# A change to a kernel

A Trainium2 kernel in raw Bass. Each change is traced through the code before it is run; then its result is given, and at the end why.

## The inputs

From the reference program:

~~~python
D_MODEL = 2048
BATCH = 1
SEQ = 256
DEPTH = 1
CHUNK = 64
CONV_WIDTH = D_MODEL
CONV_K = 3
SSM_WIDTH = D_MODEL // 2
SSM_GROUP = 16
SSM_GROUPS = SSM_WIDTH // SSM_GROUP
SSM_STATE = 64
DT_MIN = 0.001
DT_MAX = 0.1
RMS_EPS = 1e-6
_SIZES = (CONV_WIDTH, CONV_WIDTH, CONV_WIDTH, CONV_WIDTH,
          SSM_WIDTH, SSM_WIDTH,
          D_MODEL, D_MODEL)
N_IN = int(sum(_SIZES))
SPLITS = tuple(int(s) for s in np.cumsum(_SIZES)[:-1])
HEAD_DIM = 64
ATTN_WIDTH = D_MODEL // 2
RWKV_WIDTH = D_MODEL - ATTN_WIDTH
N_ATTN_HEADS = ATTN_WIDTH // HEAD_DIM
N_RWKV_HEADS = RWKV_WIDTH // HEAD_DIM
DILATED_PATTERNS = ((128, 1), (512, 4), (2048, 16))
REL_BUCKETS = 32
REL_MAX_DIST = 2048
RWKV_DECAY_RANK = max(32, int(round(1.8 * RWKV_WIDTH ** 0.5 / 32)) * 32)
RWKV_A_RANK = max(32, int(round(1.8 * RWKV_WIDTH ** 0.5 / 32)) * 32)
RWKV_GATE_RANK = max(32, int(round(0.6 * RWKV_WIDTH ** 0.8 / 32)) * 32)
IN_COLS = 3 * ATTN_WIDTH + RWKV_COLS
GN_EPS = 64e-5
def setup_inputs(seed=0):
    out = dict(first_inputs(seed))
    for name, value in second_inputs(seed + 1).items():
        if name != "x":
            out[name + "_2"] = value
    return out
def setup_inputs(seed=0):
    import zlib
    import numpy as np
    out = dict(_drawn_inputs(seed))
    spreads = {}
    factors = {'norm_g': 4.303,
     'a_re': 64.0,
     'a_im': 64.0,
     'log_dt': 64.0,
     'b_re': 64.0,
     'b_im': 64.0,
     'c_re': 64.0,
     'c_im': 64.0,
     'b_glu': 64.0,
     'rwkv_w_up_2': 2.884,
     'rwkv_a0_2': 3.196,
     'rwkv_k_k_2': 28.604,
     'rwkv_ln_w_2': 2.88,
     'rwkv_ln_b_2': 7.432}
    for name, (base, spread) in spreads.items():
        noise = np.random.default_rng([zlib.crc32(name.encode()), seed]).standard_normal(out[name].shape)
        drawn = base * np.exp(spread * noise) if base else spread * noise
        out[name] = __import__('jax').numpy.asarray(drawn.astype(out[name].dtype))
    for name, factor in factors.items():
        out[name] = (out[name] * factor).astype(out[name].dtype)
    return out
~~~

## The kernel

This version passes the check below. Parts that the changes do not touch are left out, as marked.

~~~python
import math
from contextlib import ExitStack
import numpy as np
import concourse.bass as bass
# ... lines 5 to 10 stand in the diff
P = 128
L = 256
D = 2048
KB = D // P
SSM = 1024
SB = SSM // P
STATE_TILES = 64 * 64 // P
TPB = STATE_TILES // SB
EPS = 1e-6
FFN = 5632
FB = FFN // P
HEADS = 16
PAIRS = HEADS // 2
CH = 64
NCH = L // CH
INV = 16
DECAY_SCALE = math.exp(-0.5)
GN_EPS = 64e-5
ATTN_SCALE = 64 ** -0.5
ROUND = 1.5 * 2.0 ** 23
TWO_PI = 2 * math.pi
SIN_SCALE = 6.283185
PI_A = 6.28125
PI_B = 0.0019350051879882812
PI_C = TWO_PI - PI_A - PI_B
U = 1024
RING = 4
STREAM = [("u", 8, 16), ("zb", 8, 16), ("conv", 64, 160), ("gb", 16, 32), ("outa", 16, 32), ("glu", 8, 8),
          ("outb", 16, 16), ("wo", 16, 32), ("lora", 3, 6), ("rkv", 24, 48), ("qkv", 0, 48),
          ("wouta", 0, 16), ("woutb", 16, 16), ("ffn", 88, 176), ("down", 16, 96)]
UNIT0, BLOCK0 = {}, {}
_u = _b = 0
for _n, _blk, _units in STREAM:
    UNIT0[_n], BLOCK0[_n] = _u, _b
    _u += _units
    _b += _blk
UNITS_MAIN = UNIT0["down"]
UNITS = _u
PCOLS = {}
_c = 0
for _n, _w in [("norm_g", 16), ("conv0", 16), ("conv1", 16), ("conv2", 16), ("final_g", 16),
               ("norm1", 16), ("norm2", 16), ("final2", 16), ("b_glu", 8), ("d_skip", 8),
               ("mix_rkv", 24), ("mix_lo", 3), ("w0", 8), ("a0", 8), ("k_k", 8), ("k_a", 8),
               ("r_k", 8), ("ln_w", 8), ("ln_b", 8), ("a_re", 32), ("a_im", 32), ("log_dt", 32)]:
    PCOLS[_n] = (_c, _w)
    _c += _w
NPAR = _c
CCOLS = {}
# ... lines 59 to 65 stand in the diff
class At:
    def __init__(self, c, m=0, i=None):
        self.c, self.m, self.i = c, m, i
    def __add__(self, k):
        return At(self.c + k, self.m, self.i)
    def v(self, k=0):
        return self.c + k if self.i is None else self.i * self.m + (self.c + k)
    def turns(self, ring, k=0):
        assert self.m % ring == 0
        n = self.c // ring + k
        return n if self.i is None else self.i * (self.m // ring) + n
class Links:
    def __init__(self, eng, sem):
        self.eng, self.sem, self.base, self.k, self.per, self.i = eng, sem, 0, 0, 0, None
    def __call__(self, ins):
        self.k += 1
        ins.then_inc(self.sem, 1)
        self.wait()
    def wait(self):
        n = self.base + self.k
        self.eng.wait_ge(self.sem, n if self.i is None else self.i * self.per + n)
    def loop(self, i, per, start=0):
        self.turned = self.base + self.k
        self.base, self.k, self.i, self.per = self.turned - per * start, 0, i, per
    def done(self, turns):
        assert self.k == self.per, f"the loop's body has {self.k} links"
        self.base, self.k, self.i = self.turned + self.per * turns, 0, None
def hybrid_kernel(nc, wmain, wdown, bst_dram, cst_dram, par_dram, const_dram, x_dram, lora_dram,
                  gup_dram, bias_dram, out_dram):
    ctx = ExitStack()
    with ctx:
        base = -(-nc.sbuf_base // 64) * 64
        ctx.enter_context(nc.sbuf_tensor("arena", [P, nc.sbuf_usable_end // 4 - base // 4 - 32], F32))
        K = 1024
        def at(name, offset, shape, dtype=F32):
            return nc.alloc_sbuf_tensor_at(name, [P, *shape], dtype, offset=base + offset)
        def sem(name):
            return ctx.enter_context(nc.semaphore(name))
        raw = at("w_raw", 0, [RING, U])
        whi = at("w_hi", 16 * K, [RING, U], F32R)
        wlo = at("w_lo", 32 * K, [RING, U], F32R)
# ... lines 107 to 112 stand in the diff
        acc = at("acc", small + 2 * K, [2, L])
        tz = at("tz", small + 4 * K, [2, L])
        gt = at("gt", small + 6 * K, [2, L])
        f = at("f_val", small + 8 * K, [2, L])
        tmp = at("tmp", small + 10 * K, [2, L])
        sq = at("sq", small + 12 * K, [2, L])
        gg = at("gg", small + 14 * K, [KB])
        phi = at("phi", small + 14 * K + 64, [STATE_TILES])
        rho = at("rho", small + 14 * K + 192, [STATE_TILES])
        work = small + 14 * K + 320
        def wk(name, kb, shape, dtype=F32):
            assert base + work + kb * K + 4 * int(np.prod(shape)) <= nc.sbuf_usable_end, name
            return at(name, work + int(kb * K), shape, dtype)
        def hilo(name, kb, blocks):
            t = wk(name, kb, [2, blocks, L], F32R)
            return t, t[:, 0, :, :], t[:, 1, :, :]
        xs, xh, xl = hilo("xs", 0, KB)
        yas, yah, yal = hilo("yas", 32, KB)
        ug = at("u_then_gelu", 48 * K, [SB, L])
        szb = at("silu_zb", 56 * K, [SB, L])
        sga = wk("gate_a", 64, [KB, L])
        sqx = wk("sqx", 64, [KB, L])
        sgb = wk("sig_gb", 80, [KB, L])
        vbuf = tz[:, 0, :]
        convv = sq[:, 0, :]
        convc = wk("conv_cgv", 119, [L + 2])
        ones0, eps0 = gt[:, 0, 0:P], gt[:, 1, 0:1]
        cosi = wk("cos_t", 80, [TPB, L])
        sini = wk("sin_t", 84, [TPB, L])
        turn = wk("turns", 88, [TPB, L])
        frac = wk("turn_frac", 92, [TPB, L])
        bstage, ustage = wk("b_stage", 96, [2, P]), wk("u_stage", 97, [L])
        m1, m2, whole_turns = wk("m1", 100, [2, L]), wk("m2", 102, [2, L]), wk("whole_turns", 100, [TPB, L])
        gs = [wk("g_scan", 104, [2, L]), acc]
        o1, o2 = turn[:, 0:2, :], turn[:, 2:4, :]
        hs = wk("h_state", 106, [2, 2, L])
        cstage = wk("c_stage", 110, [TPB, 2, 32])
        cp = wk("c_prime", 111, [SB, TPB, 2, 32])
        craw = wk("c_raw", 32, [2, STATE_TILES, 32])
        cw = wk("c_work", 40, [2, STATE_TILES, 32])
        sv = {n: wk("s_" + n, 48 + i / 8, [STATE_TILES]) for i, n in enumerate(
            ["dt", "theta", "kk", "t0", "t1", "t2", "abs", "sin", "cos", "er", "den", "lr", "li",
             "kre", "kim", "nkim"])}
        ybs, ybh, ybl = hilo("ybs", 0, SB)
        yos, yoh, yol = hilo("yos", 48, SB)
        ms, mh, ml = hilo("ms", 0, KB)
        ns, nh, nl = hilo("ns", 32, KB)
        lora = wk("lora_up", 88, [1024])
        zs = wk("z_shift", 92, [L + 2])
        lo = wk("lora_lo", 94, [L])
        sgl = sq
        zr = wk("rkv", 64, [24, L])
        qkv = wk("qkv", 88, [6, L])
        aa = wk("a_gate", 0, [8, L])
        sw = wk("sig_w", 8, [8, L])
        abr = wk("ar_hat", 16, [2, 8, L])
        ba, br = abr[:, 0, :, :], abr[:, 1, :, :]
        bb = wk("b_hat", 112, [8, L])
        rs, en = wk("kk_root", 96, [8, L]), wk("e_neg", 104, [8, L])
        kr, rr, vr = zr[:, 0:8, :], zr[:, 8:16, :], zr[:, 16:24, :]
        pc = at("chunk_decay", small + 8 * K + 256, [8, NCH])
        gup = wk("g_up", 112, [2, 1024])
        bkc = wk("bk_chunk", 32, [8, 2, CH])
        ga, *grs = (wk(n, o, [2, 8, CH]) for n, o in (("g_a", 88), ("g_r_even", 36), ("g_r_odd", 92)))
        st = wk("stack", 48, [8, 2, CH])
        bkt = wk("bk_tokens", 52, [8, P])
        mat = {n: wk("m_" + n, o, [8, CH]) for n, o in [
            ("n", 96), ("f", 98), ("nt", 40), ("w", 42), ("n2", 44), ("n2t", 46), ("n4", 56),
            ("n4t", 58), ("md", 60)]}
        xv = at("x_chunk", small + 6 * K, [8, CH])
        state = wk("state", 62, [8, CH])
        gnt = wk("gn_tmp", 32, [8, L])
        gsb = wk("out_gate", 48, [8, L])
        vt = wk("v_tok", 100, [2, P])
        pt = wk("p_t", 97, [2, 384])
        biasb = at("bias", small + 2 * K, [2, 2, 384])
        eb = wk("e_val", 94, [2, 384])
        mxs = at("row_max", small + 8 * K, [2, 2, 2, 4])
        x3s, x3h, x3l = hilo("x3s", 0, KB)
        atth, attl = wk("att_h", 0, [8, L], F32R), wk("att_l", 101, [8, L], F32R)
        rwh, rwl = wk("rwkv_h", 40, [8, L], F32R), wk("rwkv_l", 56, [8, L], F32R)
        acts, ah, al = hilo("act", 32, FB)
        main = ctx.enter_context(nc.psum_tensor("ps_main", [P, 4, 512], F32))
        aux = ctx.enter_context(nc.psum_tensor("ps_aux", [P, 4, 512], F32))
        def par_c(name, j):
            c, w = PCOLS[name]
            if isinstance(j, int):
                return par[:, c + j:c + j + 1]
            return par[:, bass.ds(j + c, 1)]
        def cst(name):
            c, w = CCOLS[name]
            return const[:, c:c + w]
        w_loaded = [sem(f"w_loaded{s}") for s in range(RING)]
        hi_ready, lo_ready, unit_used = sem("hi_ready"), sem("lo_ready"), sem("unit_used")
        bank_free = [sem(f"bank_free{b}") for b in range(4)]
        x_loaded = [sem(f"x_loaded{c}") for c in range(4)]
        par_loaded, const_loaded, c_loaded = sem("par_loaded"), sem("const_loaded"), sem("c_loaded")
        dve_link, act_link, pool_link = sem("dve_link"), sem("act_link"), sem("pool_link")
        xsq_ready, acc_ready, ssq_ready, root_ready = sem("xsq_ready"), sem("acc_ready"), sem("ssq_ready"), sem("root_ready")
        xg_ready, xn_ready, xhi_ready, xs_ready = sem("xg_ready"), sem("xn_ready"), sem("xhi_ready"), sem("xs_ready")
        u_staged, ones_ready, c_prime, ga_copied, ga_sig = sem("u_staged"), sem("ones_ready"), sem("c_prime"), sem("ga_copied"), sem("ga_sig")
        ybh_ready, f_ready, mh_ready, x_again = sem("ybh_ready"), sem("f_ready"), sem("mh_ready"), sem("x_again")
        in_ready = sem("in_ready")
        rstd_ready, rstd2_ready = sem("rstd_ready"), sem("rstd2_ready")
        gate_out = sem("gate_out")
        s_act, s_dve = sem("scan_par_act"), sem("scan_par_dve")
        scan_const = sem("scan_const")
        b_loaded, c_staged, turns_ready, frac_ready, trig_ready = (
            sem("b_loaded"), sem("c_staged"), sem("turns_ready"), sem("frac_ready"), sem("trig_ready"))
        bu_ready, bu_used, h_ready, h_used, y_used = sem("bu_ready"), sem("bu_used"), sem("h_ready"), sem("h_used"), sem("y_used")
        gs_ready = sem("gs_ready")
        ya_ready, gelu_ready, yb_ready, glu_out, yo_ready, m_ready = (
            sem("ya_ready"), sem("gelu_ready"), sem("yb_ready"), sem("glu_out"), sem("yo_ready"), sem("m_ready"))
        res_ready, sq_ready = sem("res_ready"), sem("sq_ready")
        out_stored = sem("out_stored")
        norm_sum, norm_root, ms_ready = sem("norm_sum"), sem("norm_root"), sem("ms_ready")
        lora_loaded, gup_loaded = sem("lora_loaded"), sem("gup_loaded")
        lo_shifted, lo_act, up_mm, up_act = sem("lo_shifted"), sem("lo_act"), sem("up_mm"), sem("up_act")
        affine_par, act_log, rkv_out, kk_ready, kk_clamped, kk_root, kk_unit = (
            sem(n) for n in ("affine_par", "act_log", "rkv_out", "kk_ready", "kk_clamped", "kk_root", "kk_unit"))
        affine_ready, decay_sum, decay_excl, decay_exp, rk_ready, bonus_ready, head_mm = (
            sem(n) for n in ("affine_ready", "decay_sum", "decay_excl", "decay_exp", "rk_ready", "bonus_ready", "head_mm"))
        staged, core_mm, core_act, core_dve = sem("staged"), sem("core_mm"), sem("core_act"), sem("core_dve")
        core_pre, core_start = sem("core_pre"), sem("core_start")
        fin_mm, fin_act, fin_dve, gu_mm = sem("fin_mm"), sem("fin_act"), sem("fin_dve"), sem("gu_mm")
        gate_sb = sem("gate_sb")
        bias_loaded = [sem("bias_loaded0"), sem("bias_loaded1")]
        bias_ready, sc_mm, vt_mm, vt_sb, e_ready, max_ready, p_ready, pn_ready, pt_mm, pt_sb, o_mm, att_ready = (
            sem(n) for n in ("bias_ready", "sc_mm", "vt_mm", "vt_sb", "e_ready", "max_ready", "p_ready",
                             "pn_ready", "pt_mm", "pt_sb", "o_mm", "att_ready"))
        rwkv_ready, act_ready = sem("rwkv_ready"), sem("act_ready")
        out_ready = sem("out_ready")
        qk_free, bonus_out = [sem("qk_free0"), sem("qk_free1")], sem("bonus_out")
        wa_free, x3h_ready = [sem("wa_free0"), sem("wa_free1")], sem("x3h_ready")
        def down_width(u):
            return U if u < 5 else U // 2
        def hrow(h):
            return slice(64 * h, 64 * h + 64)
        GO = 1
        SCAN_BU, SCAN_IN, SCAN_Y = (0, 3), (0, 1, 4, 5), (5, 9)
        KINDS = ("za", "v", "cg", "bg", "ga") * 2
        def conv_bank(p):
            return p - p // 5
        PIECES = ((0, 2), (2, 4), (4, 8), (8, 12), (12, 16))
        MM = {n: k + 1 for k, n in enumerate(
            ["n2", "n2t", "vt", "n4", "n4t", "w2", "n8", "w4", "bkt", "w8", "x", "qt", "q", "md", "q2", "g0", "g1",
             "g2", "mt", "n", "sa", "y", "s"])}
        DV = {n: k + 1 for k, n in enumerate(
            ["n2t", "n4t", "w2", "w4", "w8", "qt", "t1", "gm0", "g1", "gm1", "sa", "nf", "w1", "y", "s"])}
        AC = {n: k + 1 for k, n in enumerate(["n2", "vt", "n4", "n8", "bkt", "x", "q", "md", "q2", "mt"])}
        MM_NEXT, DV_NEXT = ("g0", "g2", "n", "s"), ("gm0", "gm1", "nf", "w1", "s")
        A, B, C = [aux[:, 0], aux[:, 1]], [aux[:, 2], aux[:, 3]], [main[:, 2], main[:, 3]]
        OUT = {"n2": A, "n2t": C, "vt": B, "n4": A, "n4t": C, "w2": B, "n8": A, "w4": C, "bkt": B, "w8": A, "x": C,
               "qt": B, "q": A, "md": C, "q2": B, "g1": C, "mt": A, "n": C, "sa": B, "y": A}
        G0, G2, S = aux[:, 0:2, :], aux[:, 2:4, :], aux[:, 2, :]
        PART = (4, 4, 4, 2, 2)
        def steps(names, left_out, name, last):
            order = list(names)
            k, n = order.index(name), 1
            while last and k - n >= 0 and order[k - n] in left_out:
                n += 1
            return n
        block = ctx.enter_context(nc.Block())
        @block.sync
        def _(sp):
            for c in (0, 2):
                sp.dma_start(x[:, 4 * c:4 * c + 4, :], x_dram[:, 4 * c:4 * c + 4, :]).then_inc(x_loaded[c], 16)
            sp.wait_ge(x_loaded[0], 16)
            for s in range(RING):
                sp.dma_start(raw[:, s, :], wmain[s]).then_inc(w_loaded[s], 16)
# ... lines 283 to 306 left out
        def _(pool):
# ... lines 308 to 363 left out
            link.done(SB - 1)
# ... lines 365 to 372 left out
            def add_count(i, s):
                pool.wait_ge(bias_loaded[s], i * 16 + 16)
                nc.gpsimd.tensor_tensor(biasb[:, s, :, :], biasb[:, s, :, :],
                                        cst("lncount").unsqueeze(1).to_broadcast([P, 2, 384]), ALU.add)\
# ... lines 377 to 393 left out
        def _(act):
# ... lines 395 to 433 left out
            for b in range(8):
# ... lines 435 to 441 left out
                if b == 2:
# ... lines 443 to 447 left out
                    nc.scalar.activation(sv["cos"][:, :], sv["abs"][:, :], ACT.Sin, scale=-SIN_SCALE,
                                         bias=cst("halfpi")).then_inc(s_act, 1)
# ... lines 450 to 459 left out
            def angles(i):
                c, _ = CCOLS["iota"]
# ... lines 462 to 465 left out
            def trig(i):
# ... lines 467 to 470 left out
                nc.scalar.activation(cosi[:, :, :], cosi[:, :, :], ACT.Sin, scale=-SIN_SCALE,
                                     bias=cst("halfpi")).then_inc(trig_ready, 1)
            n0, g0 = UNIT0["conv"], BLOCK0["conv"]
            def conv(i, i0, last=False):
                for p, kind in enumerate(KINDS):
# ... lines 476 to 495 left out
                    elif kind == "ga":
# ... lines 497 to 509 left out
            links.done(SB - 1)
# ... lines 511 to 555 left out
            def root(src, dst, scale, eps="eps"):
                nc.scalar.activation(dst, src, ACT.Sqrt, bias=cst(eps), scale=scale).then_inc(norm_root, 1)
# ... lines 558 to 573 left out
            for b in range(24):
# ... lines 575 to 586 left out
                if b in (9, 10):
                    act.wait_ge(up_act, 8)
                    act.wait_ge(affine_par, 1)
                    for j in range(4 * b - 36, 4 * b - 32):
                        ins = nc.scalar.activation(ba[:, j, :], aa[:, j, :], ACT.Identity, bias=gg[:, j:j + 1],
                                                   scale=par_c("k_a", j))
                    ins.then_inc(affine_ready, 1)
                if b == 11:
                    act.wait_ge(decay_sum, 1)
                    nc.scalar.activation(en[:, :, :], br[:, :, :], ACT.Exp, scale=DECAY_SCALE).then_inc(decay_exp, 1)
                if b == 12:
                    act.wait_ge(decay_excl, 1)
                    nc.scalar.activation(br[:, :, :], br[:, :, :], ACT.Exp, scale=-DECAY_SCALE).then_inc(decay_exp, 1)
# ... lines 600 to 653 left out
            def core(i, last):
                def copy(name, dst):
                    act.wait_ge(core_mm, i * len(MM) + MM[name] + GO)
                    for h in range(2):
                        ins = nc.scalar.activation(dst[hrow(h), :, :].rearrange("p j n -> p (j n)"),
                                                   OUT[name][h][hrow(h), :], ACT.Copy)
# ... lines 660 to 664 left out
                for h in range(2):
                    ins = nc.scalar.activation(st[hrow(1 - h), :, h, :], OUT["vt"][h][hrow(1 - h), :]
                                               .rearrange("p (j n) -> p j n", n=CH), ACT.Copy)
# ... lines 668 to 672 left out
                for h in range(2):
                    ins = nc.scalar.activation(bkt[:, 4 * h:4 * h + 4, :].rearrange("p j n -> p (j n)"), OUT["bkt"][h], ACT.Copy)
# ... lines 675 to 695 left out
            for c in range(4):
                act.wait_ge(fin_mm, 4 + c + 1)
                nc.scalar.activation(four(gnt, c), aux[:, c, :], ACT.Ln, bias=cst("gneps"), scale=1.0 / 64)\
# ... lines 699 to 747 left out
        def _(dve):
# ... lines 749 to 909 left out
            link.done(SB - 1)
# ... lines 911 to 971 left out
            link.done(4)
# ... lines 973 to 1000 left out
            c, _ = CCOLS["inchunk"]
            inchunk = const[:, c:c + L]
            c, _ = PCOLS["k_a"]
            V.tensor_scalar(gg[:, 0:8], par[:, c:c + 8], -1.0, 1.0, ALU.mult, ALU.add).then_inc(affine_par, 1)
            for b in range(24):
# ... lines 1006 to 1013 left out
                if b in (8, 9):
                    dve.wait_ge(up_act, 8)
                    for j in range(4 * b - 32, 4 * b - 28):
                        ins = V.tensor_tensor_scan(br[:, j, :], inchunk, sw[:, j, :], 0.0, ALU.mult, ALU.add)
                    if b == 9:
                        ins.then_inc(decay_sum, 1)
                if b == 10:
                    dve.wait_ge(decay_sum, 1)
                    V.tensor_tensor(sw[:, :, :], br[:, :, :], sw[:, :, :], ALU.subtract).then_inc(decay_excl, 1)
# ... lines 1023 to 1028 left out
                if b == 13:
                    dve.wait_ge(affine_ready, 2)
                    dve.wait_ge(kk_ready, 8)
                    link(V.tensor_tensor(kr, kr, ba[:, :, :], ALU.mult))
# ... lines 1033 to 1038 left out
                if b == 17:
                    dve.wait_ge(decay_exp, 3)
                    link(V.scalar_tensor_tensor(ba[:, :, :], bb[:, :, :], -1.0, sw[:, :, :], ALU.mult, ALU.mult))
                if b == 19:
                    link(V.tensor_tensor(bb[:, :, :], aa[:, :, :], en[:, :, :], ALU.mult))
                if b == 20:
                    link(V.tensor_copy(pc[:, :, :], br[:, :, :].rearrange("p j (c t) -> p j c t", t=CH)[:, :, :, CH - 1]))
                    link(V.tensor_tensor(br[:, :, :], br[:, :, :], rr, ALU.mult))
# ... lines 1047 to 1051 left out
            def stage(i):
                t = tokens(i)
                for h in range(2):
                    V.tensor_copy(bkc[hrow(h), :, h, :], bb[hrow(h), :, t])
                    ins = V.tensor_copy(bkc[hrow(h), :, 1 - h, :], kr[hrow(h), :, t])
                ins.then_inc(staged, 1)
            def tokens(i):
                return slice(i * CH, (i + 1) * CH) if isinstance(i, int) else bass.ds(i * CH, CH)
# ... lines 1060 to 1105 left out
            def mask(name, h):
                c, w = CCOLS[name]
                return const[hrow(h), c:c + w].unsqueeze(1).to_broadcast([64, 8, w])
            def flat(t, h):
                return t[hrow(h), :, :].rearrange("p j n -> p (j n)")
            def heads(bank_, h):
                return bank_[h][hrow(h), :].rearrange("p (j n) -> p j n", n=CH)
            def masked_products(h, banks, r):
                cm, _ = CCOLS["maskg"]
                both = banks.rearrange("p b (j n) -> p (b j) n", n=P)
                m = const[:, cm:cm + P].unsqueeze(1).to_broadcast([P, 8, P])
                V.tensor_tensor(ga[:, h, :, :], both[:, :, 0:CH], m[:, :, 0:CH], ALU.mult)
                return V.tensor_tensor(r[:, h, :, :], both[:, :, CH:P], m[:, :, CH:P], ALU.mult)
            def diagonal_and_rest(banks, which=(0, 1)):
                for h in which:
                    V.tensor_tensor(mat["n"][hrow(h), :, :], heads(banks, h), mask("mdiag", h), ALU.mult)
                    V.tensor_tensor(mat["f"][hrow(h), :, :], heads(banks, h), mask("moff", h), ALU.mult)
                    ins = V.tensor_tensor(mat["nt"][hrow(h), :, :], ga[hrow(h), h, :, :], mask("mdiagt", h), ALU.mult)
                return ins
            cm, _ = CCOLS["eye64"]
            eye = const[:, cm:cm + CH].unsqueeze(1).to_broadcast([P, 8, CH])
# ... lines 1127 to 1131 left out
            masked_products(0, main[:, 0:2, :], grs[0])
            dve.wait_ge(core_pre, 2)
            link(masked_products(1, main[:, 2:4, :], grs[0]))
            outputs(PAIRS - 1)
            link(V.memset(state[:, :, :], 0.0))
# ... lines 1137 to 1153 left out
            def chunk(i, last=False):
                def mm(name):
                    dve.wait_ge(core_mm, i * len(MM) + MM[name] + GO)
                def done(name, ins):
                    ins.then_inc(core_dve, steps(DV, DV_NEXT, name, last))
                    dve.wait_ge(core_dve, i * len(DV) + DV[name])
                def take(name, dst):
                    mm(name)
                    for h in range(2):
                        ins = V.tensor_copy(flat(dst, h), OUT[name][h][hrow(h), :])
                    done(name, ins)
                def plus(name, dst, old):
                    mm(name)
                    for h in range(2):
                        ins = V.tensor_tensor(flat(dst, h), flat(old, h), OUT[name][h][hrow(h), :], ALU.add)
                    done(name, ins)
# ... lines 1170 to 1174 left out
                for h in range(2):
                    V.memset(st[hrow(h), :, h, :], 0.0)
# ... lines 1177 to 1184 left out
                done("t1", V.tensor_tensor(mat["n2t"][:, :, :], mat["nt"][:, :, :], eye, ALU.add))
                if not last:
                    mm("g0")
                    done("gm0", masked_products(0, G0, grs[(i + 1) % 2]))
                plus("g1", mat["n4t"], mat["n2t"])
                wout_lo()
                if not last:
                    mm("g2")
                    done("gm1", masked_products(1, G2, grs[(i + 1) % 2]))
                    wout_add()
                    mm("n")
                    diagonal_and_rest(OUT["n"], (0,))
                mm("sa")
                for h in range(2):
                    ins = V.tensor_copy(st[hrow(h), :, h, :], heads(OUT["sa"], h))
                done("sa", ins)
                if not last:
                    done("nf", diagonal_and_rest(OUT["n"], (1,)))
                    done("w1", V.tensor_tensor(mat["w"][:, :, :], mat["nt"][:, :, :], eye, ALU.add))
# ... lines 1204 to 1207 left out
                for h in range(2):
                    ins = V.tensor_copy(vr[hrow(h), :, tokens(i)], heads(OUT["y"], h))
                done("y", ins)
                if not last:
                    mm("s")
                    link(V.tensor_tensor(state[:, :, :], state[:, :, :],
                                         S.rearrange("p (j n) -> p j n", n=CH), ALU.add))
                    done("s", V.tensor_tensor(state[:, :, :], state[:, :, :], pc[:, :, i:i + 1].to_broadcast([P, 8, CH]),
# ... lines 1216 to 1283 left out
            link.done(FB // 2 - 1)
# ... lines 1285 to 1311 left out
        def _(pe):
# ... lines 1313 to 1389 left out
            with pe.Fori(0, SB) as i:
                for p, kind in enumerate(KINDS):
# ... lines 1392 to 1396 left out
                    if kind == "ga":
# ... lines 1398 to 1423 left out
            def norm_total(n, w):
                pe.wait_ge(acc_ready, n - 1)
                nc.tensor.matmul(aux[:, 3, 0:w], cst("ones"), acc[:, :, :].rearrange("p a n -> p (a n)")[:, 0:w],
# ... lines 1427 to 1445 left out
                nc.tensor.matmul(aux[:, 2 + j % 2, 0:L], lora[64:128, cols], lo[64:128, :], start=True, stop=True)\
                    .then_inc(up_mm, 1)
            def over_heads(src):
                for c in range(4):
                    ins = nc.tensor.matmul(aux[:, c, :], cst("hones"), src[:, 2 * c:2 * c + 2, :]
                                           .rearrange("p j n -> p (j n)"), start=True, stop=True)
                return ins
            for b in range(8, 12):
                column(At(n0 + 2 * b), At(g0 + b), ns)
            pe.wait_ge(kk_ready, 8)
            pe.wait_ge(up_act, 8)
            over_heads(rs).then_inc(head_mm, 1)
            with pe.Fori(3, 6) as i:
                for b in range(4):
                    column(At(n0 + 2 * b, 8, i), At(g0 + b, 4, i), ns)
            pe.wait_ge(bonus_ready, 1)
            pe.wait_ge(kk_clamped, 1)
            over_heads(rs).then_inc(head_mm, 1)
            def pair_scores(p):
                g = 3 * (p % 2)
                q, k = qkv[:, g, :], qkv[:, g + 1, :]
                for b in (3 * p + 1, 3 * p + 2):
                    pe.wait_ge(qk_free[b % 2], b // 2 + 1)
                pe.wait_ge(e_ready, 2 * p + GO)
                for h in range(2):
                    out = main[:, 2 + h, :]
                    nc.tensor.matmul(out[:, 0:P], q[hrow(h), 0:P], k[hrow(h), 0:P], start=True, stop=True)
                    ins = nc.tensor.matmul(out[:, P:384], q[hrow(h), P:L], k[hrow(h), :], start=True, stop=True)
                ins.then_inc(sc_mm, 1)
            def pair_values(p):
                if p >= 2:
                    pe.wait_ge(att_ready, p - 1 + GO)
                for b in range(2):
                    ins = nc.tensor.transpose(aux[:, 2 + p % 2, L + b * P:L + (b + 1) * P],
                                              qkv[:, 3 * (p % 2) + 2, b * P:(b + 1) * P], cst("ident"))
                ins.then_inc(vt_mm, 1)
            def pair_probs(p):
                pe.wait_ge(pn_ready, 2 * p + 2)
                pe.wait_ge(pt_sb, p + GO)
                for h in range(2):
                    for b in range(3):
                        ins = nc.tensor.transpose(aux[:, h, b * P:(b + 1) * P], eb[:, h, b * P:(b + 1) * P], cst("ident"))
                ins.then_inc(pt_mm, 1)
            def pair_output(p):
                pe.wait_ge(pt_sb, p + 1 + GO)
                pe.wait_ge(vt_sb, p + 1)
                for h in range(2):
                    out = aux[hrow(h), 2 + p % 2, 0:L]
                    nc.tensor.matmul(out, vt[:, 0, hrow(h)], pt[:, h, 0:L], start=True, stop=False)
                    ins = nc.tensor.matmul(out[:, P:L], vt[:, 1, hrow(h)], pt[:, h, L:384], start=False, stop=True)
                ins.then_inc(o_mm, 1)
            for g in range(BLOCK0["qkv"] - 3, BLOCK0["qkv"] - 1):
                pe.wait_ge(bank_free[g % 4], g // 4 + 1)
            n0 = UNIT0["qkv"]
            for b in range(24):
                s, c = divmod(b, 3)
                if b >= 2:
                    pe.wait_ge(qk_free[b % 2], b // 2)
                whole(At(n0 + 2 * b), main[:, b % 2, 0:L], ns)
                if b == 3:
                    for g in (BLOCK0["qkv"] - 4, BLOCK0["qkv"] - 1):
                        pe.wait_ge(bank_free[g % 4], g // 4 + 1)
                    pe.wait_ge(bonus_out, 2)
                if c == 0 and s >= 1:
                    pair_scores(s - 1)
                    pair_values(s - 1)
                    if s >= 2:
                        pair_output(s - 2)
                if c == 2 and s >= 1:
                    pair_probs(s - 1)
            cm, _ = CCOLS["eye64"]
            def toks(i):
                return slice(i * CH, (i + 1) * CH)
            def every_head(banks, fn):
                for j in range(8):
# ... lines 1521 to 1526 stand in the diff
                                           bkc[hrow(h), j, :, :].rearrange("p a n -> p (a n)"),
                                           abr[hrow(h), :, j, toks(i)], start=True, stop=True)
                return ins
            def a_with_b(i, banks):
                return every_head(banks, lambda j, h: (ba[hrow(h), j, toks(i)], bkc[hrow(h), j, h, :]))
            pair_scores(PAIRS - 1)
            pair_values(PAIRS - 1)
            pair_output(PAIRS - 2)
            pe.wait_ge(staged, 1)
            for b in range(2):
                pe.wait_ge(qk_free[b], 12)
            with_a_and_r(0, 0, main[:, 0:2, :]).then_inc(core_pre, 1)
            pair_probs(PAIRS - 1)
            with_a_and_r(0, 1, main[:, 2:4, :]).then_inc(core_pre, 1)
            pair_output(PAIRS - 1)
            a_with_b(0, A).then_inc(core_pre, 1)
            pe.wait_ge(att_ready, PAIRS + GO)
            n0 = UNIT0["wouta"]
            blocks = [0]
            def wout(count):
                for _ in range(count):
                    j, k = divmod(blocks[0], 8)
                    s, out, w = (n0 + j) % RING, main[:, j % 2, 0:L], slice(k * P, k * P + P)
                    if k == 0:
                        pe.wait_ge(lo_ready, n0 + j + 1)
                        if j >= 2:
                            pe.wait_ge(wa_free[j % 2], j // 2)
                    nc.tensor.matmul(out, whi[:, s, w], atth[:, k, :], start=(k == 0), stop=False)
                    nc.tensor.matmul(out, whi[:, s, w], attl[:, k, :], start=False, stop=False)
                    ins = nc.tensor.matmul(out, wlo[:, s, w], atth[:, k, :], start=False, stop=(k == 7))
                    if k == 7:
                        ins.then_inc(unit_used, 1)
                    blocks[0] += 1
            for i in range(NCH):
                last = i == NCH - 1
                def dv(name, back=0):
                    pe.wait_ge(core_dve, (i - back) * len(DV) + DV[name])
                def ac(name):
                    pe.wait_ge(core_act, i * len(AC) + AC[name])
                def done(name, ins):
                    ins.then_inc(core_mm, steps(MM, MM_NEXT, name, last))
                def prod(name, w, v):
                    done(name, every_head(OUT[name], lambda j, h: (mat[w][hrow(h), j, :], mat[v][hrow(h), j, :])))
                if i:
                    dv("w1", 1)
                    dv("y", 1)
                else:
                    pe.wait_ge(core_start, 1)
                prod("n2", "nt", "n")
                prod("n2t", "n", "nt")
                if i:
                    dv("s", 1)
                for j in range(8):
                    for h in range(2):
                        ins = nc.tensor.matmul(OUT["vt"][h][hrow(1 - h), j * CH:(j + 1) * CH], vr[hrow(h), j, toks(i)],
                                               const[hrow(h), cm:cm + CH], start=True, stop=True)
                done("vt", ins)
                wout(2)
                ac("n2")
                dv("n2t")
                prod("n4", "n2t", "n2")
                prod("n4t", "n2", "n2t")
                ac("vt")
                prod("w2", "n2", "w")
                wout(2)
                ac("n4")
                dv("n4t")
                prod("n8", "n4t", "n4")
                wout(2)
                dv("w2")
                prod("w4", "n4", "w")
                for j in range(8):
                    ins = nc.tensor.transpose(OUT["bkt"][j // 4][:, (j % 4) * P:(j % 4 + 1) * P],
                                              bkc[:, j, :, :].rearrange("p a n -> p (a n)"), cst("ident"))
                done("bkt", ins)
                wout(2)
                ac("n8")
                dv("w4")
# ... lines 1605 to 1616 stand in the diff
                prod("qt", "f", "w")
                prod("q", "w", "f")
                ac("x")
                done("md", every_head(OUT["md"], lambda j, h: (mat["w"][hrow(h), j, :], const[hrow(h), cm:cm + CH])))
                wout(2 if not last else 1)
                dv("qt")
                ac("q")
                prod("q2", "nt", "n")
                if not last:
                    pe.wait_ge(staged, i + 2)
                    done("g0", with_a_and_r(i + 1, 0, G0))
                    wout(1)
                else:
                    wout(2)
                ac("q2")
                dv("t1")
                ac("md")
                prod("g1", "n4", "n2t")
                if not last:
                    done("g2", with_a_and_r(i + 1, 1, G2))
                wout(2)
                if not last:
                    dv("gm0")
                dv("g1")
                prod("mt", "md", "n4t")
                if not last:
                    wout(2)
                    done("n", a_with_b(i + 1, OUT["n"]))
                    wout(3)
                    dv("gm1")
                else:
                    wout(2)
                ac("mt")
                done("sa", every_head(OUT["sa"], lambda j, h: (mat["n2"][hrow(h), j, :], xv[hrow(h), j, :])))
# ... lines 1651 to 1662 stand in the diff
                        for h in range(2):
                            ins = nc.tensor.matmul(S[hrow(h), j * CH:(j + 1) * CH], bkt[:, j, hrow(h)], st[:, j, h, :],
                                                   start=True, stop=True)
                    done("s", ins)
                    wout(6)
                assert blocks[0] == 8 * sum(PART[:i + 1])
            pe.wait_ge(core_dve, (NCH - 1) * len(DV) + DV["y"])
            def sum_heads(src, c):
                nc.tensor.matmul(aux[:, c, :], cst("hones"), src[:, 2 * c:2 * c + 2, :].rearrange("p j n -> p (j n)"),
                                 start=True, stop=True).then_inc(fin_mm, 1)
            def gate_block(j):
                cols = slice(j * P, (j + 1) * P)
                out = main[:, 2 + j // 2 % 2, (j % 2) * L:(j % 2 + 1) * L]
                nc.tensor.matmul(out, gup[:, 0, cols], sgl[:, 0, :], start=True, stop=False)
                nc.tensor.matmul(out, gup[0:32, 1, cols], sgl[0:32, 1, :], start=False, stop=True).then_inc(gu_mm, 1)
            for c in range(4):
                sum_heads(vr, c)
            pe.wait_ge(gup_loaded, 16)
            for j in range(4):
                gate_block(j)
            wout(8)
            for c in range(4):
                pe.wait_ge(fin_act, c + 1)
                sum_heads(gnt, c)
            for j in range(4, 8):
                pe.wait_ge(gate_sb, j // 2 - 1)
                gate_block(j)
            wout(8)
            assert blocks[0] == 8 * KB
            pe.wait_ge(gate_sb, 4)
            for b in range(2):
                pe.wait_ge(wa_free[b], KB // 2)
            n0, g0 = UNIT0["woutb"], BLOCK0["woutb"]
            for b in range(KB):
                free(At(g0 + b))
                unit(At(n0 + b), bank(At(g0 + b)), (rwh, rwl), 0, 8, True, True, (rwkv_ready, 0, 2) if b == 0 else None)
            n0, g0 = UNIT0["ffn"], BLOCK0["ffn"]
            for b in range(4):
                column(At(n0 + 2 * b), At(g0 + b), x3s, (in_ready, KB) if b == 0 else None)
                if b == 0:
                    norm_total(3, L)
            with pe.Fori(1, FB // 2) as i:
                for b in range(4):
                    column(At(n0 + 2 * b, 8, i), At(g0 + b, 4, i), x3s)
            n0, g0 = UNIT0["down"], BLOCK0["down"]
            pe.wait_ge(act_ready, FB)
            with pe.Fori(0, KB // 4) as i:
                for b in range(4):
                    g = At(g0 + b, 4, i)
                    free(g)
                    for u in range(6):
                        unit(At(n0 + 6 * b + u, 24, i), bank(g), acts, 8 * u, down_width(u) // P, u == 0, u == 5)
            norm_total(4, L)
def _columns(w, cols):
    k = w.shape[0] // P
    return w[:, cols].reshape(k, P, P).transpose(1, 0, 2).reshape(P, k * P)
def _units(w, cols):
    return list(_columns(w, cols).reshape(P, -1, U).transpose(1, 0, 2))
def _rows(v):
    return np.asarray(v).reshape(-1, P).T
def _stream(w_in, w_out_a, w_glu, w_out_b, w_o, w_in_2, w_out_2, w_gate_up):
    def blk(start, j):
        return slice(start + j * P, start + (j + 1) * P)
    v, bg, cg, za, u, zb, ga, gb = (0, 2048, 4096, 6144, 8192, 9216, 10240, 12288)
    out = []
    for j in range(8):
        out += _units(w_in, blk(u, j))
    for j in range(8):
        out += _units(w_in, blk(zb, j))
    for j in range(16):
        for start in (za, v, cg, bg, ga):
            out += _units(w_in, blk(start, j))
    for j in range(16):
        out += _units(w_in, blk(gb, j))
# ... lines 1737 to 1769 left out
def _constants():
    c = np.zeros((P, NCONST), np.float32)
    def put(name, a):
        at, w = CCOLS[name]
        c[:a.shape[0], at:at + w] = a
    n, m = np.arange(P)[:, None], np.arange(P)[None, :]
    put("iota", np.tile(np.arange(L, dtype=np.float32), (P, 1)))
    put("inchunk", np.tile((np.arange(L) % CH > 0).astype(np.float32), (P, 1)))
    put("round", np.full((P, 1), ROUND))
# ... lines 1779 to 1781 left out
    s, t = n % CH, m % CH
    put("maskg", np.where(m < CH, s < t, s <= t).astype(np.float32))
    n, m = np.arange(CH)[:, None], np.arange(CH)[None, :]
    put("mdiag", np.tile(((m < n) & (m // INV == n // INV)).astype(np.float32), (2, 1)))
    put("mdiagt", np.tile(((m > n) & (m // INV == n // INV)).astype(np.float32), (2, 1)))
    put("moff", np.tile((m // INV < n // INV).astype(np.float32), (2, 1)))
    put("eye64", np.tile(np.eye(CH), (2, 1)))
    d = _spans()
    count = (d >= 0).astype(int) * ((d <= 128).astype(int) + (d % 4 == 0) + (d % 16 == 0))
    put("lncount", np.where(count > 0, np.log(np.maximum(count, 1)), -1e30))
    put("halfpi", np.full((P, 1), math.pi / 2))
    put("eps", np.full((P, 1), EPS))
    put("gneps", np.full((P, 1), GN_EPS))
    return c
def _layout(a):
# ... lines 1797 to 1812 left out
    def put(name, v):
        at, w = PCOLS[name]
        par[:, at:at + w] = _rows(v)
# ... lines 1816 to 1855 left out
~~~

## The check

Each version is built for the chip and then run in the instruction-level simulator with its race detector on. The run must end, and the outputs must be finite and agree with the reference within bounds. A version can fail by a data race, a semaphore race, a deadlock, NaN or inf, wrong values, a read of memory that it has not written, or a refusal by the build. The simulator fills memory that was never written with NaN and refuses most reads of bytes that still belong to an earlier tile.

## Change 1, to the kernel above

~~~diff
--- before.py
+++ after.py
@@ -5,6 +5,7 @@
 from concourse import mybir
 F32 = mybir.dt.float32
 F32R = mybir.dt.float32r
+BF16 = mybir.dt.bfloat16
 ALU = mybir.AluOpType
 ACT = mybir.ActivationFunctionType
 AX = mybir.AxisListType
@@ -59,7 +60,7 @@
 _c = 0
 for _n, _w in [("iota", 256), ("inchunk", 256), ("ones", 128), ("hones", 128), ("ident", 128), ("maskg", 128),
                ("mdiag", 64), ("mdiagt", 64), ("moff", 64), ("eye64", 64), ("lncount", 384), ("halfpi", 1), ("eps", 1),
-               ("gneps", 1), ("round", 1)]:
+               ("gneps", 1), ("round", 1), ("zero", 32)]:
     CCOLS[_n] = (_c, _w)
     _c += _w
 NCONST = _c
@@ -107,6 +108,8 @@
         x = at("x_res", 48 * K, [KB, L])
         par = at("par", 64 * K, [NPAR])
         const = at("const", 66 * K, [NCONST])
+        zero_b = at("zero_b", 66 * K + 4 * CCOLS["zero"][0], [CH], BF16)
+        mask_b = at("mask_b", 66 * K + 4 * CCOLS["inchunk"][0], [8 * CH], BF16)
         small = 73 * K
         rstd = at("rstd", small, [L])
         rstd2 = at("rstd2", small + 1 * K, [L])
@@ -1521,6 +1524,17 @@
                     for h in range(2):
                         ins = nc.tensor.matmul(banks[h][hrow(h), j * CH:(j + 1) * CH], *fn(j, h), start=True, stop=True)
                 return ins
+            def by_halves(banks, fn):
+                for h in range(2):
+                    nc.tensor.matmul(banks[h][hrow(h), :], zero_b[hrow(h), :], mask_b[hrow(h), :], start=True, stop=False)
+                for j in range(8):
+                    for h in range(2):
+                        nc.tensor.matmul(banks[h][hrow(h), j * CH:(j + 1) * CH], *fn(j, h), start=False, stop=False)
+            def by_whole(banks, fn):
+                for j in range(8):
+                    for h in range(2):
+                        ins = nc.tensor.matmul(banks[h][hrow(h), j * CH:(j + 1) * CH], *fn(j, h), start=False, stop=(j == 7))
+                return ins
             def with_a_and_r(i, h, banks):
                 for j in range(8):
                     ins = nc.tensor.matmul(banks[:, j // 4, (j % 4) * P:(j % 4 + 1) * P],
@@ -1605,12 +1619,8 @@
                 prod("w8", "n2", "w")
                 wout(1)
                 ac("bkt")
-                for j in range(8):
-                    for h in range(2):
-                        out = OUT["x"][h][hrow(h), j * CH:(j + 1) * CH]
-                        nc.tensor.matmul(out, ba[hrow(h), j, toks(i)], state[hrow(h), j, :], start=True, stop=False)
-                        ins = nc.tensor.matmul(out, ga[:, h, j, :], st[:, j, h, :], start=False, stop=True)
-                done("x", ins)
+                by_halves(OUT["x"], lambda j, h: (ba[hrow(h), j, toks(i)], state[hrow(h), j, :]))
+                done("x", by_whole(OUT["x"], lambda j, h: (ga[:, h, j, :], st[:, j, h, :])))
                 if not last:
                     wout(2)
                 dv("w8")
@@ -1651,12 +1661,8 @@
                 if not last:
                     wout(3)
                 dv("sa")
-                for j in range(8):
-                    for h in range(2):
-                        out = OUT["y"][h][hrow(h), j * CH:(j + 1) * CH]
-                        nc.tensor.matmul(out, state[hrow(h), j, :], br[hrow(h), j, toks(i)], start=True, stop=False)
-                        ins = nc.tensor.matmul(out, st[:, j, h, :], grs[i % 2][:, h, j, :], start=False, stop=True)
-                done("y", ins)
+                by_halves(OUT["y"], lambda j, h: (state[hrow(h), j, :], br[hrow(h), j, toks(i)]))
+                done("y", by_whole(OUT["y"], lambda j, h: (st[:, j, h, :], grs[i % 2][:, h, j, :])))
                 if not last:
                     wout(2)
                     for j in range(8):
~~~

### Trace

1. The hunks, in order.
 - `BF16` is a new dtype name.
 - `("zero", 32)` is appended to the constant list, so `NCONST` grows and no earlier offset moves.
 - `zero_b` ([CH], bf16) and `mask_b` ([8 * CH], bf16) are views over the "zero" and "inchunk" columns of `const`.
 - `by_halves` and `by_whole` are new PE helpers. The first issues one start matmul per bank half and then the K=64 products; the second issues the K=128 products with stop at `j == 7`.
 - Product "x" (C = `main[:, 2]`, `main[:, 3]`) is regrouped through the helpers.
 - Product "y" (A = `aux[:, 0]`, `aux[:, 1]`) is regrouped the same way.
 - No semaphore or wait is edited.

2. Does the longer constant area run into `small`? The columns are iota 256, inchunk 256 (512), then ones, hones, ident, maskg at 128 each (1024), then mdiag, mdiagt, moff, eye64 at 64 each (1280), lncount 384 (1664), and halfpi, eps, gneps, round (1668). Zero takes columns 1668 to 1699, so `NCONST` is 1700, or 6800 bytes. `const` starts at 66 K and `small = 73 * K`, which leaves 7168 bytes. There are 368 bytes to spare.

3. Are the views placed and sized correctly? `zero_b` starts at 66 K + 4·1668 and holds 64·2 = 128 bytes, exactly 32 fp32 columns. `mask_b` starts at 66 K + 4·256 and holds 512·2 = 1024 bytes, exactly the 256 inchunk columns. Both starts are multiples of 4, which meets the element-size rule for bf16 operands.

4. Who writes those bytes? `_constants` begins with `c = np.zeros((P, NCONST), np.float32)`. No printed `put` names "zero", so columns 1668 to 1699 stay zero, and an fp32 zero is two bf16 zeros. "inchunk" is put over all 128 rows with 0.0 or 1.0. As bf16 halves, 0.0 gives 0 and 0, while 1.0 (0x3f800000) gives 0x0000 and 0x3f80, that is 0 and 1.0. Every moving element is therefore finite, zero times it is zero, and no NaN can come from the reinterpretation.

 The load into `const` is in left-out lines. PE already reads `cst("ones")`, `cst("hones")` and `cst("ident")` from this tensor long before the chunk loop, and both ACT and DVE read it too. Whether the load covers the whole tensor by `NCONST` is not printed. The new columns lie inside the tensor's declared width, and nothing shown suggests a narrower transfer.

5. Is the start matmul legal? For h = 0 it is lhsT [64, 64], rhs [64, 512], output [64, 512] fp32 on partitions 0-63 of one bank. For h = 1 the operands and output all start at partition 64. Both operands are bf16. The moving width is 512, which is the limit, and the output is 2048 bytes, one bank. The later products are fp32 by fp32. Each instruction has one dtype pair; the accumulator is fp32 in both cases.

6. Do the written-bits give the right sum? Take "x" for h = 0. The zero matmul has start=True: the Trainium skill's PSUM page says this clears the bits of the bank over the written quadrants, here 0 and 1, and then writes while setting bits on its columns. So all 512 columns hold 0 with bits set. Then j = 0 adds `ba`ᵀ·`state` to columns 0-63, j = 3 adds to 192-255, j = 7 adds to 448-511, all with start=False. `by_whole` then adds `ga`ᵀ·`st` over the same eight ranges. Each range gets 0 + first + second, which is the old sum.

 h = 1 does the same on bank `main[:, 3]`, quadrants 2 and 3. In the old code each j used its own start=True, clearing the whole bank's bits, with its own second matmul following at once. In the new order, first products for all j precede all second products, so per-j starts would have broken accumulation. There is just one start per bank × quadrants here, so that hazard does not arise.

7. Could a pending group be read before its stop? The stops come at j = 7 for h = 0 and h = 1, on columns 448-511 only. `last_mm` has no effect on the hardware according to that PSUM page. As for the simulator, `pair_output` already starts over `out` (256 columns) and stops only on `out[:, P:L]`, with DVE or ACT reading afterwards, so a stop on part of the started range is an accepted shape.

8. Does the zero matmul write a bank that another engine still reads? For "x", C was last used by "w4"; before that by "n4t". The line `dv("w4")` precedes `prod("w8", ...)`, so the DVE read of C has ended before the first C write. For "y", A was last used by "mt", and `ac("mt")` precedes "sa" and "y". G0 on A was released by `dv("gm0")` before "mt". In chunk 0, chunk 1 and the last chunk these waits stand alike; in the last chunk G0 is not issued. The new whole-half write covers partitions and columns the old sixteen matmuls also covered in total, so the footprint is unchanged.

9. Are all inputs ready at the moved reads? In "x", first products read `ba`, `state`; second ones read `ga`, `st`. Moving second products later cannot weaken a wait, and the first products stay behind `ac("bkt")`, the same point as before. In "y", `br` and `state` are read behind `dv("sa")`, and `st`, `grs[i % 2]` later still. State is updated by DVE only after `mm("s")`, which follows the "s" done on PE, later than "y". No overtaking is possible there.

10. Row tiles into one bank: can two TensorE writes collide? The K=64 products for h = 0 use rows 0-63 and write bank 0 only; h = 1 uses rows 64-127 and bank 1 only, so concurrent row tiles are on different banks. Switching to K=128 uses all rows, overlapping the row groups still busy. The skill states matmuls start and complete in program order; the old code made the same 64-to-128 switch on one bank back to back, and here one other matmul lies between. The zero matmul uses the same row and column tile as the K=64 ones.

11. Does the semaphore count hold? `by_whole` returns the j = 7, h = 1 matmul, and `done("x", ...)` and `done("y", ...)` attach the same `steps` increments to it. It is the last of the product in program order, so by in-order completion bank 0 is also done. `by_halves` returns nothing, and nothing uses its result. `wout` calls do not sit inside either product and use `main[:, 0:2]`, apart from C and A.

12. Numerics: an exact zero is added first and the order of the two real terms stays, so results agree with the earlier version. The riskiest new access is the bf16 reading of `mask_b`, closed by `put("inchunk", ...)`, whose halves are 0 and 1.0, and by `np.zeros` under `zero_b`. What remains open is the unprinted constant load and any builder objection to a group mixing bf16 and fp32. The forecast is a pass.

Verdict before the run: it passes the check (chance of passing: 88 in 100).

### Result

The version was refused by the build.

~~~text
AssertionError: SBUF tensor zero_b_55 offset=90768 not aligned to 32
  line 1859, in kernel: hybrid_kernel(nc, *args, out)
  line 111, in hybrid_kernel: zero_b = at("zero_b", 66 * K + 4 * CCOLS["zero"][0], [CH], BF16)
  line 102, in at: return nc.alloc_sbuf_tensor_at(name, [P, *shape], dtype, offset=base + offset)
~~~

## Trying a fix

The build refuses the placement of `zero_b`: its byte offset 90768 is no multiple of 32. The two numbers are the message's own. The columns before "zero" come to 1668, so the view starts at `base` + 67584 + 6672 = `base` + 74256. That makes `base` 16512, which is 516 times 32, and leaves 6672 = 208 * 32 + 16 as the only misaligned term. The change set this off by appending `("zero", 32)` after four single columns. Step 3 of the trace tested only multiples of 4. A repair has to start "zero" at a multiple of 8 columns. Moving it in front of "halfpi" gives column 1664, or 6656 bytes, and offset 90752 = 2836 * 32, with no padding. `mask_b` starts 1024 bytes into `const`, at offset 85120 = 2660 * 32, so it needs no mending.

~~~diff
--- before.py
+++ after.py
@@ -60,6 +60,6 @@
 _c = 0
 for _n, _w in [("iota", 256), ("inchunk", 256), ("ones", 128), ("hones", 128), ("ident", 128), ("maskg", 128),
-               ("mdiag", 64), ("mdiagt", 64), ("moff", 64), ("eye64", 64), ("lncount", 384), ("halfpi", 1), ("eps", 1),
-               ("gneps", 1), ("round", 1), ("zero", 32)]:
+               ("mdiag", 64), ("mdiagt", 64), ("moff", 64), ("eye64", 64), ("lncount", 384), ("zero", 32),
+               ("halfpi", 1), ("eps", 1), ("gneps", 1), ("round", 1)]:
     CCOLS[_n] = (_c, _w)
     _c += _w
~~~

Offset 90752 is a multiple of 32, and `NCONST` stays 1700, so `const` still ends 368 bytes before `small`. Only "halfpi", "eps", "gneps" and "round" move, by 32 columns; printed code finds them through `CCOLS`, in `put` and in `cst` alike. What remains is what the refusal hid: the mixed bf16 and fp32 accumulation group, and the left-out load of `const`, which likely covers the whole tensor. A pass is expected. Chance of passing: 86 in 100.

The patched version read memory that it had not written, or went out of bounds.

~~~text
RuntimeError: Attempt to read data for sbuf tensor zero_b_55 (id: 13) accessed memory that's potentially conflicting with
  - const_54 (line 102, 
~~~

### A second try, on top of the first

The first patch cured the alignment refusal, and a fault that it hid now shows. The read of `zero_b_55` is refused because its bytes conflict with `const_54`; the message is cut after "line 102". `zero_b` is a second tensor laid over `const`. The data was put there through `const`, and nothing writes `zero_b`, yet `by_halves` reads it. `mask_b` lies over "inchunk" in the same way and would be refused next. A repair needs an operand with bytes and a write of its own. `const` without "zero" ends 6672 bytes after 66 K and `small` begins after 7168, which leaves 496 bytes: enough for `zero_b` (128), not for `mask_b` (1024). So DVE clears `zero_b` once before the chunks, in the last 128 bytes before `small`, and `zero_b` repeated eight times replaces `mask_b` as moving operand.

~~~diff
--- before.py
+++ after.py
@@ -60,6 +60,6 @@
 _c = 0
 for _n, _w in [("iota", 256), ("inchunk", 256), ("ones", 128), ("hones", 128), ("ident", 128), ("maskg", 128),
-               ("mdiag", 64), ("mdiagt", 64), ("moff", 64), ("eye64", 64), ("lncount", 384), ("zero", 32),
-               ("halfpi", 1), ("eps", 1), ("gneps", 1), ("round", 1)]:
+               ("mdiag", 64), ("mdiagt", 64), ("moff", 64), ("eye64", 64), ("lncount", 384), ("halfpi", 1), ("eps", 1),
+               ("gneps", 1), ("round", 1)]:
     CCOLS[_n] = (_c, _w)
     _c += _w
@@ -109,6 +109,5 @@
         par = at("par", 64 * K, [NPAR])
         const = at("const", 66 * K, [NCONST])
-        zero_b = at("zero_b", 66 * K + 4 * CCOLS["zero"][0], [CH], BF16)
-        mask_b = at("mask_b", 66 * K + 4 * CCOLS["inchunk"][0], [8 * CH], BF16)
+        zero_b = at("zero_b", 73 * K - 2 * CH, [CH], BF16)
         small = 73 * K
         rstd = at("rstd", small, [L])
@@ -1137,4 +1136,5 @@
             link(masked_products(1, main[:, 2:4, :], grs[0]))
             outputs(PAIRS - 1)
+            V.memset(zero_b[:, :], 0.0)
             link(V.memset(state[:, :, :], 0.0))
             dve.wait_ge(core_pre, 3)
@@ -1527,5 +1527,6 @@
             def by_halves(banks, fn):
                 for h in range(2):
-                    nc.tensor.matmul(banks[h][hrow(h), :], zero_b[hrow(h), :], mask_b[hrow(h), :], start=True, stop=False)
+                    nc.tensor.matmul(banks[h][hrow(h), :], zero_b[hrow(h), :],
+                                     zero_b[hrow(h), :].unsqueeze(1).to_broadcast([64, 8, CH]), start=True, stop=False)
                 for j in range(8):
                     for h in range(2):
~~~

`zero_b` now has bytes that no other printed view but the arena covers, at offset 91136 = 2848 * 32. Its clear precedes the linked clear of `state` on DVE, and PE reads it only behind `dv("w4")` of chunk 0, so it is written and ordered, with no link count changed. New risks are the repeated moving operand, whose three-dimensional shape has a precedent in `with_a_and_r`, and the still untried group of bf16 and fp32 matmuls. Chance of passing: 82 in 100.

The patched version passed the check.

The pass confirms the alignment repair and a `zero_b` with its own bytes and clear; the patched version was not run on a chip. The patch cures both faults and gives up `mask_b`. No run tested the clear or the repeated operand alone. "A repair has to start" and "A repair needs" claim too much: the second patch drops the "zero" entry altogether, and an fp32 slice read through `const`, not tried here, would need neither an aligned entry nor a write of its own. That `mask_b` "needs no mending" holds for its alignment only. The load into `const` stands in left-out lines, so that the data "was put there through `const`" is inferred from the message and the printed reads. That `mask_b` "would be refused next" is an inference.

## Why change 1 failed

Two rules decide the case. The build demands that a tensor placed by `alloc_sbuf_tensor_at`, as `at` calls it here, start at a multiple of 32 bytes; that rule comes from the message. The Trainium skill's SBUF page gives the element-size alignment of an operand, which is a different test. Before the change each printed tensor that `at` placed met the coarser rule.

The run of the first patch showed the second rule, as far as its cut message goes: the simulator ties bytes to the tensor through which they were written, and refuses most reads of them through another tensor. Before the change PE read the constants through slices of `const` itself.

On a chip. The build refuses this version, so no program exists and nothing reaches a chip.

The trace in hindsight. Step 3 closed on "Both starts are multiples of 4, which meets the element-size rule for bf16 operands". It took the allocator's demand to be no stricter. Step 2 already had the column, and the printed code hints at a coarser grain: `base` is rounded to 64, and the odd offsets `small + 14 * K + 64`, `+ 192`, `+ 320` and `small + 8 * K + 256` add multiples of 32.

Step 4 asked "Who writes those bytes?" and answered with values: zeros, and halves of 0 and 1.0. It did not ask through which tensor they are written, although the check says that most reads of bytes that still belong to an earlier tile are refused. Step 12 then called the bf16 reading "closed" by those values.

The counts in step 2 are right. Steps 6 to 11 argue about accumulation and ordering; the regrouped products passed in the patched version. Step 12 left open a builder objection to mixed dtypes; the objection that came was about placement, and the patched version still mixes bf16 and fp32 in one group.

To carry over. When a change places a new tensor by `alloc_sbuf_tensor_at` at an offset computed from a packed column table, take base plus offset modulo 32, not only modulo the element size, and look for one-column entries ahead of it. Then ask whether its bytes are written through that same tensor: in this check, right values written through an overlapping tensor are not enough for most reads.
